# A change to a kernel

A Trainium2 kernel in Tile for eight cores. Each change is traced through the code before it is run; then its result is given, and at the end why.

## The inputs

From the reference program:

~~~python
D_MODEL = 1024
BATCH = 1
SEQ = 1024
DEPTH = 2
CHUNK = 64
Q_BLOCK = 128
RMS_EPS = 1e-6
ROPE_BASE = 10000.0
RET_HEADS = 8
RET_QK_DIM = D_MODEL // RET_HEADS
RET_V_DIM = 2 * RET_QK_DIM
RET_QK_WIDTH = RET_HEADS * RET_QK_DIM
RET_WIDTH = RET_HEADS * RET_V_DIM
RET_IN = 2 * RET_QK_WIDTH + 2 * RET_WIDTH
MLA_HEADS = 8
MLA_NOPE = 128
MLA_ROPE = 64
MLA_V = 128
MLA_WIDTH = MLA_HEADS * MLA_V
Q_LORA = 384
KV_LORA = 256
MLA_IN = Q_LORA + MLA_WIDTH
kernel_name = 'yoco_retention_mla_sandwich'
_drawn_inputs = setup_float32
def setup_float32(seed: int = 0) -> dict:
    key = jax.random.key(0)
    ks = jax.random.split(key, 20)
    n_a = DEPTH // 2
    n_b = DEPTH - n_a
    f32 = jnp.float32
    def w(k, shape, fan_in):
        return jax.random.normal(k, shape, f32) * (fan_in ** -0.5)
    def gain(k, shape):
        return 1.0 + 0.02 * jax.random.normal(k, shape, f32)
    return {
        'x': jax.random.normal(ks[0], (BATCH, SEQ, D_MODEL), f32),
        'g_pre_a': gain(ks[1], (n_a, D_MODEL)),
        'w_in_a': w(ks[2], (n_a, D_MODEL, RET_IN), D_MODEL),
        'gn_gain_a': gain(ks[3], (n_a, RET_WIDTH)),
        'w_out_a': w(ks[4], (n_a, RET_WIDTH, D_MODEL), RET_WIDTH),
        'g_post_a': gain(ks[5], (n_a, D_MODEL)),
        'g_kv': gain(ks[6], (D_MODEL,)),
        'w_kv_a': w(ks[7], (D_MODEL, KV_LORA + MLA_ROPE), D_MODEL),
        'g_kv_lat': gain(ks[8], (KV_LORA,)),
        'w_uk': w(ks[9], (KV_LORA, MLA_HEADS * MLA_NOPE), KV_LORA),
        'w_uv': w(ks[10], (KV_LORA, MLA_WIDTH), KV_LORA),
        'g_pre_b': gain(ks[11], (n_b, D_MODEL)),
        'w_in_b': w(ks[12], (n_b, D_MODEL, MLA_IN), D_MODEL),
        'g_q_lat': gain(ks[13], (n_b, Q_LORA)),
        'w_uq': w(ks[14], (n_b, Q_LORA, MLA_HEADS * (MLA_NOPE + MLA_ROPE)), Q_LORA),
        'w_out_b': w(ks[15], (n_b, MLA_WIDTH, D_MODEL), MLA_WIDTH),
        'g_post_b': gain(ks[16], (n_b, D_MODEL)),
    }
def setup_float32(seed=0):
    import zlib
    import numpy as np
    out = dict(_drawn_inputs(seed))
    spreads = {}
    factors = {'gn_gain_a': 3.107,
     'g_post_a': 2.823,
     'g_kv': 3.754,
     'g_kv_lat': 3.33,
     'g_pre_b': 3.41,
     'g_q_lat': 5.023,
     'g_post_b': 4.973}
    for name, (base, spread) in spreads.items():
        noise = np.random.default_rng([zlib.crc32(name.encode()), seed]).standard_normal(out[name].shape)
        drawn = base * np.exp(spread * noise) if base else spread * noise
        out[name] = __import__('jax').numpy.asarray(drawn.astype(out[name].dtype))
    for name, factor in factors.items():
        out[name] = (out[name] * factor).astype(out[name].dtype)
    return out
def setup_inputs():
    return {k: jnp.asarray(v).astype(jnp.bfloat16) for k, v in setup_float32(0).items()}
~~~

## The kernel

This version passes the check below.

~~~python
import numpy as np
import ml_dtypes
import concourse.bass as bass
from concourse import mybir
from concourse.kernels.custom_comms.mesh import (
    tile_mesh_alltoall_device,
)
from concourse.libnrt import (
    PhysicalAddress,
    get_dma_mask_from_physical,
    logical_to_physical_core_id,
)
F32 = mybir.dt.float32
BF = mybir.dt.bfloat16
F16 = mybir.dt.float16
ALU = mybir.AluOpType
ACT = mybir.ActivationFunctionType
AX = mybir.AxisListType
GROUPS = [list(range(8))]
EPS = 1e-6
def input_shard_spec():
    return {}
def _tables():
    S, P = 1024, 128
    pos = np.arange(S, dtype=np.float64)
    log_g = np.log(1.0 - np.exp2(-5.0 - np.arange(8, dtype=np.float64)))
    m = np.arange(P)[:, None]
    n = np.arange(P)[None, :]
    loc = np.arange(P) - 64.0
    qs = np.exp(log_g[:, None] * loc[None])[:, :, None]
    ks = np.exp(-log_g[:, None] * loc[None])[:, :, None] * 128.0 ** -0.5
    g128 = np.broadcast_to(np.exp(128.0 * log_g)[:, None, None], (8, P, 1))
    pad = np.zeros((8, P, 5))
    dm = np.where(m // 64 > n // 64, 0.0, 1.0)[None] * np.where(
        (m > n)[None], np.exp(2.0 * log_g[:, None, None] * (m - n)[None]), 1.0)
    inv = 10000.0 ** (-np.arange(32, dtype=np.float64) / 32)
    ang = pos[:, None] * inv[None]
    cos, sin = np.cos(ang), np.sin(ang)
    kcs = np.concatenate([cos, cos, sin, sin], 1).reshape(8, P, 128)
    qt = np.concatenate([cos, cos, -sin, sin], 1).reshape(8, P, 128).transpose(0, 2, 1)
    percore = np.concatenate([dm, kcs, qt], 2).astype(np.float32)
    scales = np.concatenate([qs, ks, g128, pad], 2).astype(np.float32)
    inv = 10000.0 ** (-np.arange(64, dtype=np.float64) / 64)
    ang = pos[:, None] * inv[None]
    rt = np.stack([np.cos(ang), np.sin(ang)], 1).reshape(8, P, 2, 64).transpose(1, 0, 2, 3)
    rt = np.ascontiguousarray(rt).astype(np.float16)
    ident = np.eye(P)
    msk = np.where((m // 64 < n // 64), -1e30, 0.0)
    cst = np.concatenate([ident, msk], 1).astype(ml_dtypes.bfloat16)
    return percore, scales, rt, cst, ident.astype(np.float16)
def gather0(tc, dsts, srcs):
    def phys(lg, node):
        return logical_to_physical_core_id(lg, node, trn_type="TRN2")
    route = get_dma_mask_from_physical
    with tc.collective(replica_groups=GROUPS, shared_outs=dsts, sems=len(dsts)) as cc:
        for arm in tc.SwitchCoreId([mybir.EngineType.Pool], n=256):
            rank = arm.logical % 8
            node = arm.node_id_4 & 1
            base = arm.logical - rank
            if rank:
                to = phys(base, node)
                pa = PhysicalAddress.from_phys(to)
                for d, s, sem in zip(dsts, srcs, cc.sems):
                    cc.remote_dma(d[:, rank - 1], s, remote_sem=sem, pid=pa.pnc, routing_id=pa.rid,
                                  dma_engine_mask=route(arm.pa.phys, to))
            else:
                cc.wait_entry_barrier(synchronizes=dsts)
                n = sum(bin(route(phys(base + r, node), arm.pa.phys)).count("1") for r in range(1, 8))
                for d, sem in zip(dsts, cc.sems):
                    cc.wait_inc(sem, n, acquire=[d])
def kernel(tc, ins, outs):
    nc = tc.nc
    out = outs[0]
    percore, scales, rt, cst, id16 = _tables()
    NPC = percore.shape[2]
    d_pc = nc.inline_tensor(percore, name="percore_tab")
    d_sc = nc.inline_tensor(scales, name="scale_tab")
    d_rt = nc.inline_tensor(rt, name="ret_rope_tab")
    d_cst = nc.inline_tensor(cst, name="ident_mask_tab")
    d_id = nc.inline_tensor(id16, name="ident_half_tab")
    pid = nc.sync.partition_id()
    wp_cm = tc.sbuf_pool(name="w", bufs=1)
    ap_cm = tc.sbuf_pool(name="act", bufs=2)
    sp_cm = tc.sbuf_pool(name="small", bufs=4)
    xp_cm = tc.sbuf_pool(name="xp", bufs=1)
    wp, ap_, sp, xp = wp_cm.__enter__(), ap_cm.__enter__(), sp_cm.__enter__(), xp_cm.__enter__()
    x2 = ins["x"][0]
    wia = ins["w_in_a"][0]
    xo = wp.tile([128, 1024], BF, name="xo")
    xs = [wp.tile([128, 1024], BF, name=f"x{j}", tag=f"x{j}") for j in range(8)]
    cstt = wp.tile([128, 256], BF, name="cstt")
    ident, mask = cstt[:, 0:128], cstt[:, 128:256]
    idh = wp.tile([128, 128], F16, name="idh")
    pc = wp.tile([128, NPC], F32, name="pc")
    psc = wp.tile([128, 8], F32, name="psc")
    rtt = wp.tile([128, 8, 2, 64], F16, name="rtt")
    gpa = wp.tile([128, 8], BF, name="gpa")
    wraw = [wp.tile([128, 4, 768], BF, name=f"wraw{k}", tag=f"wr{k}") for k in range(2)]
    def load_win(a, n):
        rows = wia[a * 128:(a + n) * 128, :].rearrange("(k p) c -> p k c", p=128)
        if n == 1:
            for lo, nb, b0, c in ((256, 3, 1, 256), (0, 6, 0, 128)):
                nc.sync.dma_start(
                    out=wraw[a // 4][:, a % 4, lo:lo + 2 * c].rearrange("p (b c) -> p b c", b=2),
                    in_=rows.rearrange("p k (b c) -> p (k b) c", b=nb)[:, b0:b0 + 2, bass.ds(pid * c, c)])
        else:
            for lo, src, c in ((256, 2048, 256), (512, 4096, 256), (0, 0, 128), (128, 1024, 128)):
                nc.sync.dma_start(out=wraw[a // 4][:, a % 4:a % 4 + n, lo:lo + c], in_=rows[:, :, src:src + 8 * c][:, :, bass.ds(pid * c, c)])
    def load_x(j, eng=nc.sync):
        eng.dma_start(out=xs[j][:], in_=x2[j * 128:(j + 1) * 128, :])
    nc.scalar.dma_start(out=cstt[:], in_=d_cst[:, :])
    load_x(0, nc.scalar)
    load_x(1, nc.scalar)
    g8 = wp.tile([8, 128], BF, name="g8")
    nc.scalar.dma_start(out=g8[:], in_=ins["g_pre_a"][0].rearrange("(k p) -> k p", p=128))
    for a, n in ((0, 1), (1, 1), (2, 2), (4, 3), (7, 1)):
        load_win(a, n)
    nc.sync.dma_start(out=psc[:], in_=d_sc[bass.ds(pid, 1)].squeeze(0))
    load_x(2)
    load_x(3)
    nc.sync.dma_start(out=idh[:], in_=d_id[:, :])
    nc.sync.dma_start(out=rtt[:], in_=d_rt[:, :, :, :])
    load_x(4)
    nc.sync.dma_start(out=pc[:], in_=d_pc[bass.ds(pid, 1)].squeeze(0))
    for j in range(5, 8):
        load_x(j)
    nc.sync.dma_start(out=xo[:], in_=x2[bass.ds(pid * 128, 128), :])
    gng = wp.tile([128, 2], BF, name="gng")
    gkv = wp.tile([128, 8], BF, name="gkv")
    gpb = wp.tile([128, 8], BF, name="gpb")
    gql = wp.tile([128, 3], BF, name="gql")
    gkl = wp.tile([128, 2], BF, name="gkl")
    gpoa = wp.tile([128, 1024], BF, name="gpoa")
    gpob = wp.tile([128, 1024], BF, name="gpob")
    with nc.allow_non_contiguous_dma(reason="gains by partition"):
        nc.sync.dma_start(out=gng[:], in_=ins["gn_gain_a"][0][bass.ds(pid * 256, 256)].rearrange("(k p) -> p k", p=128))
    with nc.allow_non_contiguous_dma(reason="gains by partition"):
        nc.sync.dma_start(out=gkv[:], in_=ins["g_kv"].rearrange("(k p) -> p k", p=128))
        nc.sync.dma_start(out=gpb[:], in_=ins["g_pre_b"][0].rearrange("(k p) -> p k", p=128))
    wka = wp.tile([128, 8, 320], BF, name="wka")
    nc.sync.dma_start(out=wka[:], in_=ins["w_kv_a"].rearrange("(k p) c -> p k c", p=128))
    wib3 = ins["w_in_b"][0].rearrange("(k p) c -> p k c", p=128)
    wibq = wp.tile([128, 8, 384], BF, name="wibq")
    nc.sync.dma_start(out=wibq[:], in_=wib3[:, :, 0:384])
    wuq = wp.tile([128, 3, 8, 192], BF, name="wuq")
    nc.sync.dma_start(out=wuq[:], in_=ins["w_uq"][0].rearrange("(k p) (h c) -> p k h c", p=128, h=8))
    woa = [xp.tile([128, 4, 1024], BF, name=f"woa{k}") for k in range(4)]
    for k in range(4):
        nc.sync.dma_start(out=woa[k][:], in_=ins["w_out_a"][0][k * 512:(k + 1) * 512, :].rearrange("(k p) c -> p k c", p=128))
    with nc.allow_non_contiguous_dma(reason="gains by partition"):
        nc.sync.dma_start(out=gql[:], in_=ins["g_q_lat"][0].rearrange("(k p) -> p k", p=128))
        nc.sync.dma_start(out=gkl[:], in_=ins["g_kv_lat"].rearrange("(k p) -> p k", p=128))
    nc.sync.dma_start(out=gpoa[:], in_=ins["g_post_a"][0:1, :].to_broadcast([128, 1024]))
    wibg = wp.tile([128, 8, 1024], BF, name="wibg")
    wuk, wuv, wob = [], [], []
    def late_loads():
        for nm, lst, base in (("w_uk", wuk, 0), ("w_uv", wuv, 1)):
            t = wp.tile([128, 2, 1024], BF, name=nm, tag=f"wr{base}")
            nc.sync.dma_start(out=t[:], in_=ins[nm].rearrange("(a p) c -> p a c", p=128))
            lst.extend([t[:, 0, :], t[:, 1, :]])
    def later_loads(after):
        for a in range(2):
            hold(nc.sync.dma_start(out=wibg[:, 4 * a:4 * a + 4, :], in_=wib3[:, 4 * a:4 * a + 4, 384:1408]), after)
        for h in range(8):
            t = wp.tile([128, 1024], BF, name=f"wob{h}", tag=f"x{h}")
            d = nc.sync.dma_start(out=t[:], in_=ins["w_out_b"][0][h * 128:(h + 1) * 128, :])
            hold(d, after)
            wob.append(t)
        d = nc.sync.dma_start(out=gpob[:], in_=ins["g_post_b"][0:1, :].to_broadcast([128, 1024]))
        hold(d, after)
    def hold(d, after):
        tc.add_manual_dep(d.ins, after.ins.name, mybir.DependencyInfo(mybir.DependencyClass.Sync, mybir.DependencyReason.DATA), reason="load after exchange")
    neghalf = wp.tile([128, 8], F32, name="neghalf")
    nc.gpsimd.memset(neghalf[:], -0.5)
    def rsqrt(o, i):
        return nc.gpsimd.tensor_tensor(out=o, in0=i, in1=neghalf[:, 0:1], op=ALU.pow)
    def rsqrt_of(o, i, c, tag, op=ALU.add):
        m = sp.tile([128, 1], F32, name="m" + tag)
        if op == ALU.add and not isinstance(c, float):
            nc.gpsimd.tensor_tensor(out=m[:], in0=i, in1=c, op=op)
        else:
            nc.gpsimd.tensor_scalar(out=m[:], in0=i, scalar1=c, scalar2=None, op0=op)
        return rsqrt(o, m[:])
    gnf = wp.tile([128, 2], F32, name="gnf")
    r8 = wp.tile([128, 8], F32, name="r8")
    sq8 = wp.tile([128, 8], F32, name="sq8")
    sk8 = wp.tile([128, 8], F32, name="sk8")
    rh8 = wp.tile([128, 8], F32, name="rh8")
    ss8 = wp.tile([128, 8], F32, name="ss8")
    ms8 = wp.tile([128, 8], F32, name="ms8")
    ms4 = wp.tile([128, 8], F32, name="ms4")
    def stats(j0, j1):
        c = slice(j0, j1)
        for j in range(j0, j1):
            junk = ap_.tile([128, 1024], BF, name="junk", bufs=1)
            if j in (2, 3):
                nc.vector.scalar_tensor_tensor(out=junk[:], in0=xs[j][:], scalar=1.0, in1=xs[j][:], op0=ALU.mult, op1=ALU.mult, accum_out=ss8[:, j:j + 1])
            else:
                nc.scalar.activation(out=junk[:], in_=xs[j][:], func=ACT.Square, accum_out=ss8[:, j:j + 1])
        nc.vector.tensor_scalar(out=ms8[:, c], in0=ss8[:, c], scalar1=1.0 / 1024, scalar2=EPS, op0=ALU.mult, op1=ALU.add)
        nc.gpsimd.tensor_tensor(out=r8[:, c], in0=ms8[:, c], in1=neghalf[:, c], op=ALU.pow)
        nc.vector.tensor_scalar(out=sq8[:, c], in0=r8[:, c], scalar1=psc[:, 0:1], scalar2=None, op0=ALU.mult)
        nc.vector.tensor_scalar(out=sk8[:, c], in0=r8[:, c], scalar1=psc[:, 1:2], scalar2=None, op0=ALU.mult)
        nc.vector.tensor_scalar(out=ms4[:, c], in0=ms8[:, c], scalar1=4.0, scalar2=None, op0=ALU.mult)
        nc.vector.tensor_scalar(out=rh8[:, c], in0=r8[:, c], scalar1=0.5, scalar2=None, op0=ALU.mult)
    win = [xp.tile([128, 768], F16, name=f"win{k}") for k in range(8)]
    ysend = wp.tile([128, 8, 256], F16, name="ysend")
    yin = wp.tile([128, 8, 256], F16, name="yin")
    ps_cm = tc.psum_pool(name="ps", bufs=1)
    pp = ps_cm.__enter__()
    BUFS = {"A": 2, "B": 1, "C": 2, "D": 1, "E": 1, "F": 1}
    def bank(shape, dt, name, tag):
        return pp.tile(shape, dt, name=name, tag=tag, bufs=BUFS[tag])
    if True:
        xT, pqk, pvg, ev, Rs = {}, {}, {}, {}, {}
        def transposes(j):
            p = bank([128, 8, 128], BF, "xTp", "C")
            for k in range(8):
                mm = nc.tensor.transpose(p[:, k, :], xs[j][:, k * 128:(k + 1) * 128], ident)
            xT[j] = xp.tile([128, 8, 128], BF, name=f"xT{j % 4}", tag=f"xT{j % 4}")
            (nc.scalar.copy if j >= 5 else nc.vector.tensor_copy)(out=xT[j][:], in_=p[:])
            return mm
        def alloc(j):
            pqk[j] = bank([128, 256], F32, "pqk", "E" if j == 1 else "B")
            pvg[j] = bank([128, 512], F32, "pvg", "A")
        def project(j, k, part):
            if part >= 2:
                c = slice(256 * (part - 2), 256 * (part - 1))
                return nc.tensor.matmul(pvg[j][:, c], lhsT=xT[j][:, k, :], rhs=win[k][:, 256 * (part - 1):256 * part], start=(k == 0), stop=(k == 7))
            if part == 0:
                return nc.tensor.matmul(pqk[j][:], lhsT=xT[j][:, k, :], rhs=win[k][:, 0:256], start=(k == 0), stop=(k == 7))
            else:
                nc.tensor.matmul(pvg[j][:], lhsT=xT[j][:, k, :], rhs=win[k][:, 256:768], start=(k == 0), stop=(k == 7))
        qrs = {}
        def evac(j):
            if j < 2:
                evac_vg(j)
                evac_qk(j)
            else:
                evac_qk(j)
                evac_vg(j)
        def evac_qk(j):
            qk = ap_.tile([128, 2, 2, 64], F16, name="qk")
            nc.scalar.activation(out=qk[:, 0].rearrange("p a b -> p (a b)"), in_=pqk[j][:, 0:128], func=ACT.Copy, scale=sq8[:, j:j + 1])
            nc.scalar.activation(out=qk[:, 1].rearrange("p a b -> p (a b)"), in_=pqk[j][:, 128:256], func=ACT.Copy, scale=sk8[:, j:j + 1])
            evac_rope(j, qk)
        def evac_vg(j):
            v = ap_.tile([128, 256], F16, name="v", bufs=4)
            nc.scalar.activation(out=v[:], in_=pvg[j][:, 0:256], func=ACT.Copy, scale=r8[:, j:j + 1])
            th = ap_.tile([128, 256], F16, name="th")
            nc.scalar.activation(out=th[:], in_=pvg[j][:, 256:512], func=ACT.Tanh, scale=rh8[:, j:j + 1])
            u = ap_.tile([128, 256], F32, name="u", bufs=4)
            nc.vector.scalar_tensor_tensor(out=u[:], in0=th[:], scalar=1.0, in1=pvg[j][:, 256:512], op0=ALU.add, op1=ALU.mult)
            ev[j] = (v, u)
        def evac_rope(j, qk):
            t1 = ap_.tile([128, 2, 2, 64], F16, name="t1")
            t2 = ap_.tile([128, 2, 2, 64], F16, name="t2")
            qr = ap_.tile([128, 2, 2, 64], F16, name="qr", bufs=4)
            cosb = rtt[:, j, 0:1, :].to_broadcast([128, 4, 64])
            sinb = rtt[:, j, 1:2, :].to_broadcast([128, 4, 64])
            f4 = "p a b c -> p (a b) c"
            nc.vector.tensor_tensor(out=t1[:].rearrange(f4), in0=qk[:].rearrange(f4), in1=cosb, op=ALU.mult)
            nc.vector.tensor_tensor(out=t2[:].rearrange(f4), in0=qk[:].rearrange(f4), in1=sinb, op=ALU.mult)
            nc.vector.tensor_tensor(out=qr[:, :, 0], in0=t1[:, :, 0], in1=t2[:, :, 1], op=ALU.subtract)
            nc.vector.tensor_tensor(out=qr[:, :, 1], in0=t1[:, :, 1], in1=t2[:, :, 0], op=ALU.add)
            qrs[j] = qr
        ph = {}
        def phase1(j):
            qr = qrs[j]
            qkTp = bank([128, 2, 128], F16, "qkTp", "C")
            for a in range(2):
                nc.tensor.transpose(qkTp[:, a, :], qr[:, a].rearrange("p a b -> p (a b)"), idh[:])
            qkT = ap_.tile([128, 2, 128], F16, name="qkT")
            (nc.scalar.copy if j >= 5 else nc.vector.tensor_copy)(out=qkT[:], in_=qkTp[:])
            ph[j] = qkT
        def phase1b(j):
            (v, u), qr = ev[j], qrs[j]
            qkT = ph[j]
            sT = bank([128, 128], F32, "sT", "D" if j < 7 else "B")
            mm = nc.tensor.matmul(sT[:], lhsT=qkT[:, 1, :], rhs=qkT[:, 0, :], start=True, stop=True)
            if j < 7:
                R = bank([128, 256], F32, "R", "F")
                if j > 0:
                    nc.tensor.matmul(R[:], lhsT=idh[:], rhs=Rs[j][:], start=True, stop=False)
                nc.tensor.matmul(R[:], lhsT=qr[:, 1].rearrange("p a b -> p (a b)"), rhs=v[:], start=(j == 0), stop=True)
                Rs[j + 1] = ap_.tile([128, 256], F16, name="Rsb")
                nc.scalar.activation(out=Rs[j + 1][:], in_=R[:], func=ACT.Copy, scale=psc[:, 2:3])
            PT = ap_.tile([128, 128], F16, name="PT")
            nc.vector.tensor_tensor(out=PT[:], in0=sT[:], in1=pc[:, 0:128], op=ALU.mult)
            ph[j] = (qkT, PT)
            return mm
        def phase2(j):
            v, u = ev[j]
            qkT, PT = ph[j]
            O = bank([128, 256], F32, "O", "E" if j < 7 else "A")
            if j > 0:
                nc.tensor.matmul(O[:], lhsT=qkT[:, 0, :], rhs=Rs[j][:], start=True, stop=False)
            mm = nc.tensor.matmul(O[:], lhsT=PT[:], rhs=v[:], start=(j == 0), stop=True)
            st = sp.tile([128, 6], F32, name="st")
            nc.vector.bn_stats(out=st[:], in_=O[:])
            mv = sp.tile([128, 2], F32, name="mv")
            nc.vector.bn_aggr(out=mv[:], in_=st[:])
            ve = sp.tile([128, 1], F32, name="ve")
            nc.vector.tensor_scalar(out=ve[:], in0=mv[:, 1:2], scalar1=EPS, scalar2=ms4[:, j:j + 1], op0=ALU.add, op1=ALU.mult)
            rs = sp.tile([128, 1], F32, name="rs")
            pw = rsqrt(rs[:], ve[:])
            def fold(eng, i):
                w_, g_ = ((wka, gkv), (wibq, gpb))[i // 8]
                k = i % 8
                return eng.tensor_scalar(out=w_[:].bitcast(F16)[:, k, :], in0=w_[:, k, :], scalar1=g_[:, k:k + 1], scalar2=None, op0=ALU.mult)
            if 1 <= j < 5:
                for i in range(3):
                    hold(fold(nc.gpsimd, 4 * (j - 1) + i) if j < 4 or i < 2 else fold(nc.vector, 14), pw)
                hold(fold(nc.vector, 4 * (j - 1) + 3), pw)
            z1 = ap_.tile([128, 256], F32, name="z1")
            nc.vector.scalar_tensor_tensor(out=z1[:], in0=O[:], scalar=mv[:, 0:1], in1=u[:], op0=ALU.subtract, op1=ALU.mult)
            ph[j] = (z1, rs)
            return mm
        def phase3(j):
            z1, rs = ph[j]
            z = ap_.tile([128, 256], F16, name="z")
            zs[j] = nc.scalar.activation(out=z[:], in_=z1[:], func=ACT.Copy, scale=rs[:])
            yTp = bank([128, 2, 128], F16, "yTp", "C")
            for a in range(2):
                mm = nc.tensor.transpose(yTp[:, a, :], z[:, a * 128:(a + 1) * 128], idh[:])
            if 3 <= j < 6:
                for a in range(2):
                    nc.scalar.activation(out=ysend[:, j, a * 128:(a + 1) * 128], in_=yTp[:, a, :], func=ACT.Copy, scale=gnf[:, a:a + 1])
                return mm
            nc.vector.tensor_tensor(out=ysend[:, j, :].rearrange("p (a n) -> p a n", a=2), in0=yTp[:], in1=gng[:].unsqueeze(2).to_broadcast([128, 2, 128]), op=ALU.mult)
            return mm
        wla, wlb = wka[:].bitcast(F16), wibq[:].bitcast(F16)
        aq = xp.tile([128, 384], F32, name="aq")
        ak = xp.tile([128, 320], F32, name="ak")
        sx = sp.tile([128, 1], F32, name="sx")
        xoT = xp.tile([128, 8, 128], BF, name="xoT")
        def x_transposes():
            p = bank([128, 8, 128], BF, "xoTp", "C")
            for k in range(8):
                nc.tensor.transpose(p[:, k, :], xo[:, k * 128:(k + 1) * 128], ident)
            nc.scalar.copy(out=xoT[:], in_=p[:])
            junk = ap_.tile([128, 1024], BF, name="junk", bufs=1)
            nc.scalar.activation(out=junk[:], in_=xo[:], func=ACT.Square, accum_out=sx[:])
        zs = {}
        xmm = [(n, wl, acc, k) for n, wl, acc in ((320, wla, ak), (384, wlb, aq)) for k in range(8)]
        xps = {}
        def x_part(count, after):
            for i in range(count):
                n, wl, acc, k = xmm.pop(0)
                if k == 0:
                    xps[n] = bank([128, n], F32, "pa", "F" if n == 320 else "D")
                mm = nc.tensor.matmul(xps[n][:], lhsT=xoT[:, k, :], rhs=wl[:, k, :], start=(k == 0), stop=(k == 7))
                if i == 0:
                    hold(mm, after)
                xps["last"] = mm
                if k == 7:
                    hold(nc.scalar.copy(out=acc[:], in_=xps[n][:]), zs[7])
        wqr = wp.tile([128, 3, 8, 128], BF, name="wqr")
        warm = wp.tile([128, 512], BF, name="warm")
        nc.vector.memset(warm[:], 0.0)
        pwarm = bank([128, 512], F32, "pwarm", "F")
        def warmers(n, after=None, w=512):
            pwarm = bank([128, 512], F32, "pwarm", "F")
            for i in range(n):
                mm = nc.tensor.matmul(pwarm[:, 0:w], lhsT=warm[:, 0:128], rhs=warm[:, 0:w], start=True, stop=True)
                if i == 0 and after is not None:
                    hold(mm, after)
        warmers(7)
        transposes(0)
        tr = transposes(1)
        pg8 = bank([128, 8], BF, "pg8", "D")
        nc.tensor.transpose(pg8[:], g8[:], ident[0:8, 0:8])
        nc.vector.tensor_copy(out=gpa[:], in_=pg8[:])
        warmers(4, tr)
        stats(0, 2)
        alloc(0)
        alloc(1)
        for k in range(8):
            nc.vector.tensor_scalar(out=win[k][:], in0=wraw[k // 4][:, k % 4, :], scalar1=gpa[:, k:k + 1], scalar2=None, op0=ALU.mult)
            for j in range(2):
                project(j, k, 1)
                mm = project(j, k, 0)
            if k < 3:
                warmers(2, mm, 256)
        transposes(2)
        stats(2, 4)
        transposes(3)
        evac(0)
        def late(j):
            if j == 3:
                late_loads()
                for a in range(3):
                    nc.vector.tensor_copy(out=wqr[:, a, :, 0:64], in_=wuq[:, a, :, 128:192])
                    nc.vector.tensor_copy(out=wqr[:, a, :, 64:96], in_=wuq[:, a, :, 160:192])
                    nc.vector.tensor_copy(out=wqr[:, a, :, 96:128], in_=wuq[:, a, :, 128:160])
            if j == 2:
                x_transposes()
        def proj(j, part):
            for k in range(8):
                project(j, k, part)
        for j in range(5):
            phase1(j)
            evac(j + 1)
            alloc(j + 2)
            proj(j + 2, 1)
            phase1b(j)
            if j == 1:
                nc.vector.tensor_copy(out=gnf[:], in_=gng[:])
            if j in (0, 1):
                stats(2 * j + 4, 2 * j + 6)
            proj(j + 2, 0)
            phase2(j)
            if j > 0:
                phase3(j - 1)
            if j + 4 < 8:
                transposes(j + 4)
            late(j)
        phase1(5)
        evac(6)
        alloc(7)
        proj(7, 0)
        phase1b(5)
        proj(7, 2)
        evac_qk(7)
        phase2(5)
        phase1(6)
        phase3(4)
        proj(7, 3)
        phase1(7)
        phase1b(6)
        phase2(6)
        evac_vg(7)
        phase1b(7)
        phase3(5)
        phase3(6)
        last = phase2(7)
        mm7 = phase3(7)
        x_part(5, last)
        x_part(11, mm7)
        warmers(11, xps["last"], 256)
    tile_mesh_alltoall_device(tc, yin[:], ysend[:], replica_groups=GROUPS)
    gf = wp.tile([128, 5], F32, name="gf")
    nc.vector.tensor_copy(out=gf[:, 0:3], in_=gql[:])
    nc.vector.tensor_copy(out=gf[:, 3:5], in_=gkl[:])
    ones = wp.tile([128, 128], F16, name="ones")
    nc.gpsimd.memset(ones[:], 1.0)
    tT = xp.tile([128, 8, 128], F16, name="tT", tag="xT0")
    h1 = wp.tile([128, 1024], F16, name="h1")
    def quarters(mm, gain, tag, each=None):
        s4 = sp.tile([128, 3, 4], F32, name="s4" + tag)
        t = []
        for qd in range(4):
            c = slice(qd * 256, (qd + 1) * 256)
            py = bank([128, 256], F32, "py", "AABD"[qd])
            mm(py, c)
            tt = ap_.tile([128, 256], F16, name="tt" + tag, bufs=4)
            jk = ap_.tile([128, 512], BF, name="jk")
            def squares():
                nc.scalar.activation(out=jk[:, 0:256], in_=py[:], func=ACT.Square, scale=1.0 / 32, accum_out=s4[:, 0, qd:qd + 1])
            if each is None:
                squares()
            nc.vector.tensor_tensor(out=tt[:], in0=py[:], in1=gain[:, c], op=ALU.mult)
            if each is not None:
                squares()
            t.append(tt)
            if each is not None:
                each(qd, c, tt, s4)
        return t, s4
    def y_scale(ssum, tag):
        r2 = sp.tile([128, 1], F32, name="r" + tag)
        rsqrt_of(r2[:], ssum, EPS, "2" + tag)
        return r2
    def residual(t, r2, res, dst, after=None):
        for qd in range(4):
            c = slice(qd * 256, (qd + 1) * 256)
            i = nc.vector.scalar_tensor_tensor(out=dst[:, c], in0=t[qd][:], scalar=r2[:], in1=res[:, c], op0=ALU.mult, op1=ALU.add)
            if after is not None:
                hold(i, after)
    wgh = wibg[:].bitcast(F16)
    def mm_a(py, c):
        for kt in range(16):
            mm = nc.tensor.matmul(py[:], lhsT=yin[:, kt // 2, (kt % 2) * 128:(kt % 2 + 1) * 128],
                                  rhs=woa[kt // 4][:, kt % 4, c], start=(kt == 0), stop=(kt == 15))
            if not wob:
                later_loads(mm)
    plq = bank([128, 384], F32, "plq", "E")
    plk = bank([128, 320], F32, "plk", "F")
    last_lat = []
    def lat_part(qd, c, tt, s4):
        p = bank([128, 2, 128], F16, "tTp", "C")
        for a in range(2):
            nc.tensor.transpose(p[:, a, :], tt[:, a * 128:(a + 1) * 128], idh[:])
        k2 = slice(2 * qd, 2 * qd + 2)
        nc.vector.tensor_copy(out=tT[:, k2, :], in_=p[:])
        for pl, wl in ((plq, wlb), (plk, wla)):
            for k in (2 * qd, 2 * qd + 1):
                last_lat.append(nc.tensor.matmul(pl[:], lhsT=tT[:, k, :], rhs=wl[:, k, :], start=(k == 0), stop=(k == 7)))
        jk = ap_.tile([128, 512], BF, name="jk")
        nc.scalar.activation(out=jk[:, 0:256], in_=tt[:], func=ACT.Square, scale=(EPS / 1024) ** 0.5, accum_out=s4[:, 1, qd:qd + 1])
        if qd < 2:
            for k in range(4 * qd, 4 * qd + 4):
                nc.vector.tensor_scalar(out=wgh[:, k, :], in0=wibg[:, k, :], scalar1=gpb[:, k:k + 1], scalar2=None, op0=ALU.mult)
        jv = ap_.tile([128, 256], BF, name="jv")
        nc.vector.scalar_tensor_tensor(out=jv[:], in0=tt[:], scalar=2 * EPS / 1024, in1=xo[:, c], op0=ALU.mult, op1=ALU.mult, accum_out=s4[:, 2, qd:qd + 1])
    t, s4 = quarters(mm_a, gpoa, "a", lat_part)
    s1 = sp.tile([128, 3], F32, name="s1a")
    nc.vector.reduce_sum(out=s1[:, 0:1], in_=s4[:, 0, :], axis=AX.X)
    r2 = y_scale(s1[:, 0:1], "a")
    nc.vector.reduce_sum(out=s1[:, 1:3], in_=s4[:, 1:3, :], axis=AX.X)
    sxe = sp.tile([128, 1], F32, name="sxe")
    nc.vector.tensor_scalar(out=sxe[:], in0=sx[:], scalar1=EPS / 1024, scalar2=EPS * EPS, op0=ALU.mult, op1=ALU.add)
    lk = ap_.tile([128, 320], F16, name="lk", bufs=1)
    lq = ap_.tile([128, 384], F16, name="lq", bufs=1)
    lq_i = nc.vector.scalar_tensor_tensor(out=lq[:], in0=plq[:], scalar=r2[:], in1=aq[:], op0=ALU.mult, op1=ALU.add)
    lk_i = nc.vector.scalar_tensor_tensor(out=lk[:], in0=plk[:], scalar=r2[:], in1=ak[:], op0=ALU.mult, op1=ALU.add)
    e1 = sp.tile([128, 1], F32, name="e1")
    nc.gpsimd.tensor_scalar(out=e1[:], in0=s1[:, 1:2], scalar1=r2[:], scalar2=s1[:, 2:3], op0=ALU.mult, op1=ALU.add)
    em = sp.tile([128, 1], F32, name="em")
    nc.gpsimd.tensor_scalar(out=em[:], in0=e1[:], scalar1=r2[:], scalar2=sxe[:], op0=ALU.mult, op1=ALU.add)
    def keep_warm(n, after):
        p = bank([128, 256], F32, "pwarm", "B")
        for i in range(n):
            mm = nc.tensor.matmul(p[:], lhsT=warm[:, 0:128], rhs=warm[:, 0:256], start=True, stop=True)
            if i == 0:
                hold(mm, after)
    lat = wp.tile([128, 6, 128], F16, name="lat")
    def norm_scale(src, n, tag):
        jk = ap_.tile([128, 512], BF, name="jk")
        s2 = sp.tile([128, 1], F32, name="s" + tag)
        nc.scalar.activation(out=jk[:, 0:n], in_=src, func=ACT.Square, scale=n ** -0.5, accum_out=s2[:])
        r = sp.tile([128, 1], F32, name="r" + tag)
        return r, rsqrt_of(r[:], s2[:], em[:], "v" + tag)
    def diag(r, tag, after=None):
        dg = ap_.tile([128, 128], F16, name="dg" + tag, bufs=1)
        i = nc.vector.tensor_scalar(out=dg[:], in0=idh[:], scalar1=r[:], scalar2=None, op0=ALU.mult)
        if after is not None:
            hold(i, after)
        return dg
    def transposed(src, n, a0, g0, tag, dg=None, after=None):
        p = bank([128, n // 128, 128], F16 if dg is None else F32, "p" + tag, "C")
        for a in range(n // 128):
            if dg is None:
                mm = nc.tensor.transpose(p[:, a, :], src[:, a * 128:(a + 1) * 128], idh[:])
            else:
                mm = nc.tensor.matmul(p[:, a, :], lhsT=src[:, a * 128:(a + 1) * 128], rhs=dg[:], start=True, stop=True)
                hold(mm, after)
        if dg is None:
            i = nc.vector.tensor_tensor(out=lat[:, a0:a0 + n // 128, :], in0=p[:], in1=gf[:, g0:g0 + n // 128].unsqueeze(2).to_broadcast([128, n // 128, 128]), op=ALU.mult)
        else:
            for a in range(n // 128):
                i = nc.scalar.activation(out=lat[:, a0 + a, :], in_=p[:, a, :], func=ACT.Copy, scale=gf[:, g0 + a:g0 + a + 1])
        return mm, i
    keep_warm(3, last_lat[-1])
    rq, pwq = norm_scale(lq[:], 384, "q")
    mm, ev_k = transposed(lk[:, 0:256], 256, 0, 3, "k")
    rk, pwk = norm_scale(lk[:, 0:256], 256, "k")
    kr = ap_.tile([128, 64], F16, name="kr")
    a1 = ap_.tile([128, 64], F32, name="a1")
    a2 = ap_.tile([128, 64], F32, name="a2")
    hold(nc.vector.tensor_tensor(out=a1[:], in0=lk[:, 256:320], in1=pc[:, 128:192], op=ALU.mult), ev_k)
    hold(nc.vector.tensor_tensor(out=a2[:], in0=lk[:, 256:320], in1=pc[:, 192:256], op=ALU.mult), ev_k)
    nc.vector.tensor_tensor(out=kr[:, 0:32], in0=a1[:, 0:32], in1=a2[:, 32:64], op=ALU.subtract)
    nc.vector.tensor_tensor(out=kr[:, 32:64], in0=a1[:, 32:64], in1=a2[:, 0:32], op=ALU.add)
    r1 = sp.tile([128, 1], F32, name="r1")
    hold(rsqrt_of(r1[:], em[:], 1.0 / EPS, "1", ALU.mult), pwk)
    xp_cm.__exit__(None, None, None)
    lp_cm = tc.sbuf_pool(name="lp", bufs=1, reuse_waits="tile")
    lp = lp_cm.__enter__()
    u2 = lp.tile([128, 8, 128], F16, name="u2")
    ks = lp.tile([128, 8, 2, 128], F16, name="ks")
    ki = lp.tile([128, 8, 2, 128], F16, name="ki")
    qst = lp.tile([128, 2, 8, 128], F16, name="qs")
    qit = lp.tile([128, 2, 8, 128], F16, name="qi")
    qs2, qi = [qst[:, a] for a in range(2)], [qit[:, a] for a in range(2)]
    vs = lp.tile([128, 8, 128], F16, name="vs")
    vi = lp.tile([128, 8, 128], F16, name="vi")
    os_ = lp.tile([128, 8, 128], F16, name="os_")
    oi = lp.tile([128, 8, 128], F16, name="oi")
    every = [t[:].rearrange("p r a n -> p (r a n)").bitcast(BF)[:, 0:1792].rearrange("p (r c) -> p r c", r=7) for t in (ks, qst, ki, qit)]
    dgq = diag(rq, "q")
    dgk = diag(rk, "k")
    rbp = bank([128, 128], F32, "rb", "C")
    rb_mm = nc.tensor.matmul(rbp[:], lhsT=ones[:], rhs=dgk[:], start=True, stop=True)
    rbk = ap_.tile([128, 128], F32, name="rbk", bufs=1)
    rb_done = nc.vector.tensor_copy(out=rbk[:], in_=rbp[:])
    pk = []
    for hf in range(2):
        pk.append(bank([128, 4, 128], F32, "pk", "A"))
        for h in range(4):
            for a in range(2):
                mm = nc.tensor.matmul(pk[hf][:, h, :], lhsT=wuk[a][:, (hf * 4 + h) * 128:(hf * 4 + h + 1) * 128], rhs=lat[:, a, :], start=(a == 0), stop=(a == 1))
        if hf == 0:
            mm, ev_lat = transposed(lq[:], 384, 3, 0, "q", dgq, mm)
    hold(rb_mm, mm)
    lat_mm = rb_mm
    def v_part(hf, tag, after):
        pv = bank([128, 4, 128], F32, "pv", tag)
        for a in range(2):
            v_mm = nc.tensor.matmul(pv[:], lhsT=lat[:, a, :], rhs=wuv[a][:, hf * 512:(hf + 1) * 512], start=(a == 0), stop=(a == 1))
            hold(v_mm, after)
        return v_mm, nc.scalar.activation(out=vs[:, hf * 4:hf * 4 + 4, :], in_=pv[:], func=ACT.Copy, scale=rk[:])
    def k_evac(hf):
        h4 = slice(hf * 4, hf * 4 + 4)
        return nc.vector.tensor_tensor(out=ks[:, h4, 0, :], in0=pk[hf][:], in1=rbk[:].unsqueeze(1).to_broadcast([128, 4, 128]), op=ALU.mult)
    i = k_evac(0)
    dr1 = diag(r1, "1", i)
    krp = bank([128, 128], F32, "krp", "C")
    for a in range(2):
        hold(nc.tensor.matmul(krp[a * 64:(a + 1) * 64, :], lhsT=kr[:], rhs=dr1[:], start=True, stop=True), rb_mm)
    hold(k_evac(1), i)
    nc.scalar.copy(out=lat[:, 2, :], in_=krp[:])
    kv_done = nc.vector.tensor_copy(out=ks[:, :, 1, :], in_=lat[:, 2:3, :].to_broadcast([128, 8, 128]))
    for slot, tags, wt in ((1, "EB", wqr), (0, "FD", wuq)):
        for hf in range(2):
            h4 = slice(hf * 4, hf * 4 + 4)
            pq = bank([128, 4, 128], F32, "pq", tags[hf])
            for h in range(4):
                for a in range(3):
                    qm = nc.tensor.matmul(pq[:, h, :], lhsT=wt[:, a, hf * 4 + h, 0:128], rhs=lat[:, 3 + a, :], start=(a == 0), stop=(a == 2))
            if slot:
                rope_i = nc.vector.tensor_tensor(out=qs2[1][:, h4], in0=pq[:], in1=pc[:, 256:384].unsqueeze(1).to_broadcast([128, 4, 128]), op=ALU.mult)
            else:
                ev_q = (nc.vector.tensor_copy if hf else nc.scalar.copy)(out=qs2[0][:, h4], in_=pq[:])
    v_mm, i = v_part(0, "A", qm)
    v_mm, i = v_part(1, "A", qm)
    pairs = [(ki[:].rearrange("p r a n -> p r (a n)"), ks[:].rearrange("p r a n -> p r (a n)")), (qi[1], qs2[1]), (qi[0], qs2[0]), (vi[:], vs[:])]
    with tc.collective(replica_groups=GROUPS, shared_outs=[d for d, _ in pairs], sems=4) as cc:
        incs = [cc.remote_dma_broadcast_einops(d, a, remote_sem=sem, rearrange="R P S F -> S P R F") for (d, a), sem in zip(pairs, cc.sems)]
        for (d, _), sem, inc in zip(pairs, cc.sems, incs):
            cc.wait_inc(sem, inc, acquire=[d])
    dr12 = ap_.tile([128, 128], F16, name="dr12", bufs=1)
    hold(nc.vector.tensor_scalar(out=dr12[:], in0=idh[:], scalar1=r1[:], scalar2=r2[:], op0=ALU.mult, op1=ALU.mult), kv_done)
    hn = wp.tile([128, 8, 128], F16, name="hn")
    for hf in range(2):
        k4 = slice(hf * 4, hf * 4 + 4)
        hnp = bank([128, 4, 128], F32, "hnp", "C")
        for k in range(4):
            kk = hf * 4 + k
            hold(nc.tensor.matmul(hnp[:, k, :], lhsT=xo[:, kk * 128:(kk + 1) * 128], rhs=dr1[:], start=True, stop=False), v_mm)
            hn_mm = nc.tensor.matmul(hnp[:, k, :], lhsT=t[kk // 2][:, (kk % 2) * 128:(kk % 2 + 1) * 128], rhs=dr12[:], start=False, stop=True)
        hn_i = (nc.vector.tensor_copy if hf else nc.scalar.copy)(out=hn[:, k4], in_=hnp[:])
    residual(t, r2, xo, h1, rope_i)
    def gate(h, tag, after):
        pg = bank([128, 128], F32, "pg", tag)
        for k in range(8):
            mm = nc.tensor.matmul(pg[:], lhsT=wgh[:, k, h * 128:(h + 1) * 128], rhs=hn[:, k, :], start=(k == 0), stop=(k == 7))
            if k == 0:
                hold(mm, after)
        th2 = ap_.tile([128, 128], F16, name="th2")
        nc.scalar.activation(out=th2[:], in_=pg[:], func=ACT.Tanh, scale=0.5)
        nc.vector.scalar_tensor_tensor(out=u2[:, h], in0=th2[:], scalar=1.0, in1=pg[:], op0=ALU.add, op1=ALU.mult)
    SC = 192.0 ** -0.5
    negone = wp.tile([128, 1], F32, name="negone")
    nc.vector.memset(negone[:], -1.0)
    nb = no = 0
    sct, ptt = {}, {}
    def scores(j):
        nonlocal nb
        if j == 0:
            return scores01()
        blocks = []
        m2 = sp.tile([128, 2], F32, name="mx2")
        for b in range(0, j + 1, 4):
            e = min(b + 4, j + 1)
            sc = bank([128, 4, 128], F32, "sc", "ABAD"[nb % 4])
            nb += 1
            last = e == j + 1
            nc.tensor.matmul(sc[:, 0:e - b, :], lhsT=qi[0][:, j, :], rhs=ki[:, b:e, 0, :], start=True, stop=False)
            nc.tensor.matmul(sc[:, 0:e - b, :], lhsT=qi[1][:, j, :], rhs=ki[:, b:e, 1, :], start=False, stop=not last)
            if last:
                mm = nc.tensor.matmul(sc[:, j - b, :], lhsT=ident, rhs=mask, start=False, stop=True)
            nc.vector.reduce_max(out=m2[:, b // 4:b // 4 + 1], in_=sc[:, 0:e - b, :], axis=AX.XY)
            blocks.append((b, e, sc))
        nm = sp.tile([128, 1], F32, name="nm")
        if len(blocks) == 2:
            nc.vector.tensor_scalar(out=nm[:], in0=m2[:, 0:1], scalar1=m2[:, 1:2], scalar2=-SC, op0=ALU.max, op1=ALU.mult)
        else:
            nc.vector.tensor_scalar(out=nm[:], in0=m2[:, 0:1], scalar1=-SC, scalar2=None, op0=ALU.mult)
        sct[j] = (blocks, nm)
        return mm
    def scores01():
        nonlocal nb
        sc = bank([128, 4, 128], F32, "sc", "ABAD"[nb % 4])
        nb += 1
        m2 = sp.tile([128, 2], F32, name="mx2")
        for j, b in ((0, 0), (1, 1)):
            nc.tensor.matmul(sc[:, b:b + j + 1, :], lhsT=qi[0][:, j, :], rhs=ki[:, 0:j + 1, 0, :], start=True, stop=False)
            nc.tensor.matmul(sc[:, b:b + j + 1, :], lhsT=qi[1][:, j, :], rhs=ki[:, 0:j + 1, 1, :], start=False, stop=False)
            mm = nc.tensor.matmul(sc[:, b + j, :], lhsT=ident, rhs=mask, start=False, stop=True)
        for j, b in ((0, 0), (1, 1)):
            nc.vector.reduce_max(out=m2[:, j:j + 1], in_=sc[:, b:b + j + 1, :], axis=AX.XY)
        nm = sp.tile([128, 2], F32, name="nm2")
        nc.vector.tensor_scalar(out=nm[:], in0=m2[:], scalar1=-SC, scalar2=None, op0=ALU.mult)
        sct[0] = (sc, nm)
        return mm
    def softmax01():
        sc, nm = sct[0]
        sm = sp.tile([128, 2], F32, name="sm")
        Pt = ap_.tile([128, 8, 128], F16, name="Pt", bufs=3)
        ri = sp.tile([128, 2], F32, name="ri2")
        for j, b in ((0, 0), (1, 1)):
            nc.scalar.activation(out=Pt[:, b:b + j + 1, :], in_=sc[:, b:b + j + 1, :], func=ACT.Exp, scale=SC, bias=nm[:, j:j + 1], accum_out=sm[:, j:j + 1])
        nc.vector.reciprocal(out=ri[:], in_=sm[:])
        for j, b in ((0, 0), (1, 1)):
            nc.vector.tensor_scalar(out=Pt[:, b:b + j + 1, :], in0=Pt[:, b:b + j + 1, :], scalar1=ri[:, j:j + 1], scalar2=0.5, op0=ALU.mult, op1=ALU.mult)
        ptt[0] = ([(0, 3, sc)], Pt, None)
    def softmax(j):
        if j == 0:
            return softmax01()
        blocks, nm = sct[j]
        sm = sp.tile([128, 2], F32, name="sm")
        Pt = ap_.tile([128, 8, 128], F16, name="Pt", bufs=3)
        for b, e, sc in blocks:
            nc.scalar.activation(out=Pt[:, b:e, :], in_=sc[:, 0:e - b, :], func=ACT.Exp, scale=SC, bias=nm[:], accum_out=sm[:, b // 4:b // 4 + 1])
        ri = sp.tile([128, 1], F32, name="ri")
        if len(blocks) == 2:
            s1 = sp.tile([128, 1], F32, name="s1")
            nc.gpsimd.tensor_tensor(out=s1[:], in0=sm[:, 0:1], in1=sm[:, 1:2], op=ALU.add)
            nc.gpsimd.tensor_tensor(out=ri[:], in0=s1[:], in1=negone[:], op=ALU.pow)
        else:
            nc.vector.reciprocal(out=ri[:], in_=sm[:, 0:1])
        if j < 3:
            nc.vector.tensor_scalar(out=Pt[:, 0:j + 1, :], in0=Pt[:, 0:j + 1, :], scalar1=ri[:], scalar2=0.5, op0=ALU.mult, op1=ALU.mult)
            ptt[j] = (blocks, Pt, None)
            return
        dp = ap_.tile([128, 128], F16, name="dp")
        nc.gpsimd.tensor_scalar(out=dp[:], in0=idh[:], scalar1=ri[:], scalar2=0.5, op0=ALU.mult, op1=ALU.mult)
        ptt[j] = (blocks, Pt, dp)
    def transp(j):
        blocks, Pt, dp = ptt[j]
        PTs = ap_.tile([128, 8, 128], F16, name="PTs")
        for b, e, _ in blocks:
            ptp = bank([128, 4, 128], F16, "ptp", "C")
            for i in range(b, e):
                mm = nc.tensor.transpose(ptp[:, i - b, :], Pt[:, i, :], idh[:])
            (nc.scalar.copy if b and j < 7 else nc.vector.tensor_copy)(out=PTs[:, b:e], in_=ptp[:, 0:e - b])
        ptt[j] = (PTs, dp)
        return mm
    def values(j):
        nonlocal no
        PTs, dp = ptt[j]
        oT = bank([128, 2, 128], F32, "oT", "FE"[no % 2])
        no += 1
        if j == 0:
            for d, b, e in ((0, 0, 1), (1, 1, 3)):
                for i in range(b, e):
                    mm = nc.tensor.matmul(oT[:, d, :], lhsT=vi[:, i - b, :], rhs=PTs[:, i, :], start=(i == b), stop=(i == e - 1))
            nc.scalar.copy(out=os_[:, 0:2, :], in_=oT[:])
            return mm
        if j >= 3:
            nc.tensor.matmul(oT[:, 1, :], lhsT=ones[:], rhs=dp[:], start=True, stop=True)
        for i in range(j + 1):
            mm = nc.tensor.matmul(oT[:, 0, :], lhsT=vi[:, i, :], rhs=PTs[:, i, :], start=(i == 0), stop=(i == j))
        if j >= 3:
            ob = ap_.tile([128, 2, 128], F32, name="ob")
            nc.scalar.copy(out=ob[:], in_=oT[:])
            nc.gpsimd.tensor_tensor(out=os_[:, j, :], in0=ob[:, 0, :], in1=ob[:, 1, :], op=ALU.mult)
        else:
            nc.scalar.copy(out=os_[:, j, :], in_=oT[:, 0, :])
        return mm
    for h in range(2):
        gate(h, "EF"[h], hn_mm)
    order = [0, 3, 7, 6, 5, 4, 2]
    NT = len(order)
    scores(order[0])
    last_s = scores(order[1])
    softmax(order[0])
    gate(2, "E", last_s)
    for n in range(NT + 1):
        if n + 2 < NT:
            scores(order[n + 2])
        if n + 1 < NT:
            softmax(order[n + 1])
        if n < NT:
            last_o = transp(order[n])
        if n > 0:
            last_o = values(order[n - 1])
        if n in (3, 5):
            gate(3 + (n > 3), "C", last_o)
    for h in (5, 6, 7):
        gate(h, "ABA"[h - 5], last_o)
    keep_warm(6, last_o)
    tile_mesh_alltoall_device(tc, oi[:], os_[:], replica_groups=GROUPS)
    res = wp.tile([128, 1024], BF, name="res")
    yT = ap_.tile([128, 8, 128], F16, name="yT", bufs=1)
    for hf in range(2):
        h4 = slice(hf * 4, hf * 4 + 4)
        nc.vector.tensor_tensor(out=yT[:, h4], in0=oi[:, h4], in1=u2[:, h4], op=ALU.mult)
    def mm_b(py, c):
        for h in range(8):
            nc.tensor.matmul(py[:], lhsT=yT[:, h, :], rhs=wob[h][:, c], start=(h == 0), stop=(h == 7))
    t, s4 = quarters(mm_b, gpob, "z")
    s1 = sp.tile([128, 1], F32, name="s1z")
    nc.vector.reduce_sum(out=s1[:], in_=s4[:, 0, :], axis=AX.X)
    residual(t, y_scale(s1[:], "z"), h1, res)
    qs = [slice(qd * 256, (qd + 1) * 256) for qd in range(4)]
    gather0(tc, every, [res[:, c] for c in qs])
    for hf in range(2):
        hc = slice(hf * 512, (hf + 1) * 512)
        nc.scalar.dma_start(out=out[0][0:128, hc], in_=res[:, hc])
    for qd, c in enumerate(qs):
        nc.sync.dma_start(out=out[0][128:1024, c].rearrange("(r p) f -> p r f", p=128), in_=every[qd])
    for cm in (ps_cm, lp_cm, sp_cm, ap_cm, wp_cm):
        cm.__exit__(None, None, None)
~~~

## The check

Each version is built for the chip and then run in the instruction-level simulator with its race detector on. The run must end, and the outputs must be finite and agree with the reference within bounds. A version can fail by a data race, a semaphore race, a deadlock, NaN or inf, wrong values, a read of memory that it has not written, or a refusal by the build. The simulator fills memory that was never written with NaN and refuses most reads of bytes that still belong to an earlier tile. Tile gives a tile its slot at its first write; tiles of one tag take their slots in the order in which the code first writes them, while other ready work may be reordered; a deadlock over slots is found when the kernel is built.

## Change 1, to the kernel above

~~~diff
--- before.py
+++ after.py
@@ -470,8 +470,8 @@
         r2 = sp.tile([128, 1], F32, name="r" + tag)
         rsqrt_of(r2[:], ssum, EPS, "2" + tag)
         return r2
-    def residual(t, r2, res, dst, after=None):
-        for qd in range(4):
+    def residual(t, r2, res, dst, after=None, qds=range(4)):
+        for qd in qds:
             c = slice(qd * 256, (qd + 1) * 256)
             i = nc.vector.scalar_tensor_tensor(out=dst[:, c], in0=t[qd][:], scalar=r2[:], in1=res[:, c], op0=ALU.mult, op1=ALU.add)
             if after is not None:
@@ -551,6 +551,7 @@
                 i = nc.scalar.activation(out=lat[:, a0 + a, :], in_=p[:, a, :], func=ACT.Copy, scale=gf[:, g0 + a:g0 + a + 1])
         return mm, i
     keep_warm(3, last_lat[-1])
+    keep_warm(4, last_lat[-1])
     rq, pwq = norm_scale(lq[:], 384, "q")
     mm, ev_k = transposed(lk[:, 0:256], 256, 0, 3, "k")
     rk, pwk = norm_scale(lk[:, 0:256], 256, "k")
@@ -579,26 +580,32 @@
     every = [t[:].rearrange("p r a n -> p (r a n)").bitcast(BF)[:, 0:1792].rearrange("p (r c) -> p r c", r=7) for t in (ks, qst, ki, qit)]
     dgq = diag(rq, "q")
     dgk = diag(rk, "k")
-    rbp = bank([128, 128], F32, "rb", "C")
-    rb_mm = nc.tensor.matmul(rbp[:], lhsT=ones[:], rhs=dgk[:], start=True, stop=True)
-    rbk = ap_.tile([128, 128], F32, name="rbk", bufs=1)
-    rb_done = nc.vector.tensor_copy(out=rbk[:], in_=rbp[:])
     pk = []
     for hf in range(2):
         pk.append(bank([128, 4, 128], F32, "pk", "A"))
         for h in range(4):
             for a in range(2):
-                mm = nc.tensor.matmul(pk[hf][:, h, :], lhsT=wuk[a][:, (hf * 4 + h) * 128:(hf * 4 + h + 1) * 128], rhs=lat[:, a, :], start=(a == 0), stop=(a == 1))
+                m = nc.tensor.matmul(pk[hf][:, h, :], lhsT=wuk[a][:, (hf * 4 + h) * 128:(hf * 4 + h + 1) * 128], rhs=lat[:, a, :], start=(a == 0), stop=(a == 1))
+                if hf == 1:
+                    hold(m, mm)
+        mm = m
         if hf == 0:
+            keep_warm(1, mm)
             mm, ev_lat = transposed(lq[:], 384, 3, 0, "q", dgq, mm)
+    rbp = bank([128, 128], F32, "rb", "C")
+    rb_mm = nc.tensor.matmul(rbp[:], lhsT=ones[:], rhs=dgk[:], start=True, stop=True)
+    rbk = ap_.tile([128, 128], F32, name="rbk", bufs=1)
+    rb_done = nc.vector.tensor_copy(out=rbk[:], in_=rbp[:])
     hold(rb_mm, mm)
-    lat_mm = rb_mm
     def v_part(hf, tag, after):
         pv = bank([128, 4, 128], F32, "pv", tag)
         for a in range(2):
             v_mm = nc.tensor.matmul(pv[:], lhsT=lat[:, a, :], rhs=wuv[a][:, hf * 512:(hf + 1) * 512], start=(a == 0), stop=(a == 1))
             hold(v_mm, after)
-        return v_mm, nc.scalar.activation(out=vs[:, hf * 4:hf * 4 + 4, :], in_=pv[:], func=ACT.Copy, scale=rk[:])
+        vh = vs[:, hf * 4:hf * 4 + 4, :]
+        if hf:
+            return v_mm, nc.vector.tensor_scalar(out=vh, in0=pv[:], scalar1=rk[:], scalar2=None, op0=ALU.mult)
+        return v_mm, nc.scalar.activation(out=vh, in_=pv[:], func=ACT.Copy, scale=rk[:])
     def k_evac(hf):
         h4 = slice(hf * 4, hf * 4 + 4)
         return nc.vector.tensor_tensor(out=ks[:, h4, 0, :], in0=pk[hf][:], in1=rbk[:].unsqueeze(1).to_broadcast([128, 4, 128]), op=ALU.mult)
@@ -620,7 +627,7 @@
             if slot:
                 rope_i = nc.vector.tensor_tensor(out=qs2[1][:, h4], in0=pq[:], in1=pc[:, 256:384].unsqueeze(1).to_broadcast([128, 4, 128]), op=ALU.mult)
             else:
-                ev_q = (nc.vector.tensor_copy if hf else nc.scalar.copy)(out=qs2[0][:, h4], in_=pq[:])
+                ev_q = nc.scalar.copy(out=qs2[0][:, h4], in_=pq[:])
     v_mm, i = v_part(0, "A", qm)
     v_mm, i = v_part(1, "A", qm)
     pairs = [(ki[:].rearrange("p r a n -> p r (a n)"), ks[:].rearrange("p r a n -> p r (a n)")), (qi[1], qs2[1]), (qi[0], qs2[0]), (vi[:], vs[:])]
@@ -639,7 +646,8 @@
             hold(nc.tensor.matmul(hnp[:, k, :], lhsT=xo[:, kk * 128:(kk + 1) * 128], rhs=dr1[:], start=True, stop=False), v_mm)
             hn_mm = nc.tensor.matmul(hnp[:, k, :], lhsT=t[kk // 2][:, (kk % 2) * 128:(kk % 2 + 1) * 128], rhs=dr12[:], start=False, stop=True)
         hn_i = (nc.vector.tensor_copy if hf else nc.scalar.copy)(out=hn[:, k4], in_=hnp[:])
-    residual(t, r2, xo, h1, rope_i)
+    residual(t, r2, xo, h1, rope_i, (0, 1))
+    ra = (t, r2, xo, h1)
     def gate(h, tag, after):
         pg = bank([128, 128], F32, "pg", tag)
         for k in range(8):
@@ -780,6 +788,7 @@
     for h in (5, 6, 7):
         gate(h, "ABA"[h - 5], last_o)
     keep_warm(6, last_o)
+    residual(*ra, last_o, (2, 3))
     tile_mesh_alltoall_device(tc, oi[:], os_[:], replica_groups=GROUPS)
     res = wp.tile([128, 1024], BF, name="res")
     yT = ap_.tile([128, 8, 128], F16, name="yT", bufs=1)
~~~

### Trace

1. The diff, hunk by hunk.
   - `residual` gains `qds=range(4)`.
   - A second `keep_warm(4, last_lat[-1])`: one more `pwarm` tile on tag B, which has one slot.
   - The `rb` block (tag C, `rbk`) moves below the `pk` loop; the loop variable becomes `m`, the hf=1 matmuls get `hold(m, mm)`, a `keep_warm(1, mm)` is added, and `lat_mm` goes.
   - `v_part(1)` evacuates on Vector instead of Scalar.
   - Both `qs2[0]` halves are evacuated on Scalar.
   - `residual` for h1 is split: quarters 0,1 at the old place, quarters 2,3 after `keep_warm(6, last_o)`, held on `last_o`, through `ra = (t, r2, xo, h1)`.

2. `residual` signature. The call for `"z"` is `residual(t, y_scale(s1[:], "z"), h1, res)`, so `after=None` and `qds=range(4)`: unchanged. The call `(t, r2, xo, h1, rope_i, (0, 1))` binds six positions to six parameters. `residual(*ra, last_o, (2, 3))` expands to t, r2, xo, h1, last_o, (2, 3): also six. Columns written are 0..511 and then 512..1023, so h1 is covered once.

3. Warmers on tag B. In code order B holds `py` (qd=2), pwarm(3), pwarm(4), pwarm(1), then `pq` of slot 1, hf=1. Can the single slot form a cycle? The first pwarm needs `py` released by the multiply into `tt` and by the Square; both precede the latent matmuls. The second needs only the first one's PE matmuls. The third is held on the last `pk[0]` matmul, which needs `lat[:, 0:2]` and `wuk`, neither of which needs B. `pq` then follows. Operands `warm[:, 0:128]` and `warm[:, 0:256]` were memset early and live in `wp`. Output is 256 fp32, 1 KiB, inside one bank. No edge points back.

4. The `pk` loop by hand. On entry `mm` is the last transpose of `lk`.
   - hf=0: eight matmuls into `pk[0]`, no hold; `mm = m`. `keep_warm(1, mm)` holds on that. `transposed(lq, ..., dgq, mm)` holds its three matmuls on the same one and returns the third as `mm`.
   - hf=1: each of eight matmuls calls `hold(m, mm)` with `mm` still the q matmul, since `mm = m` comes only after the h loop. Then `mm` is the last `pk[1]` matmul.
   - After the loop, `hold(rb_mm, mm)` orders rb behind `pk[1]`.

   No instruction holds on itself or on a later one.

5. Does the q matmul ever wait for something behind `pk[1]`? It needs `dgq` (Vector, from `rq`, from `lq`), `lq`, and a C slot. C has two slots; the code order is now last `tTp`, `pk`-transpose tile, q tile, rb, krp, hnp. The q tile takes the slot of the last `tTp`, freed by the copy into `tT`. Rb takes the `lk` tile's slot, freed by `ev_k`. Krp takes the q tile's slot, freed by three Scalar activations into `lat[:, 3..5]`, and its matmuls are held on `rb_mm`. The chain is pk0 → q → pk1 → rb → krp, with no return edge.

6. Accumulation flags in `pk`. Each head opens with `start=(a == 0)`; the Trainium skill's PSUM page says that such a matmul clears the written bits of the whole bank for the quadrants it writes. Would a hold let head h+1's first matmul slip between head h's pair? All eight of hf=1 carry the same hold and need `lat[:, 0:2]`, both halves written by one `ev_k`, and one `wuk` tile. They write one bank of one tile, where Tile keeps TensorE instructions in queue order, so each pair closes before the next start. Finished heads keep their data.

7. Moved names. `rbk` is read by `k_evac`, called below its new definition. `rb_mm` is read by `hold` on krp, also below. `lat_mm` has no reader anywhere in the printed lines. `rbk` is written whole, [128,128], before either `k_evac`.

8. Tag A: `pk[0]`, `pk[1]`, `pv0`, `pv1`, two slots. `pv0` needs `k_evac(0)`, which needs rb, which is held behind the last `pk[1]` matmul; `pv1` needs `k_evac(1)`. Neither of those needs a `pv`. The v matmuls are held on `qm`, which reads `lat[:, 3:6]`; that stands behind `pk[0]` but needs no `pv`.

9. `v_part(1)` on Vector: `in0=pv[:]` is one fp32 PSUM tensor, `rk` a [128,1] fp32 pointer scalar in SBUF, output fp16 SBUF. The skill's PSUM page limits Vector to one PSUM tensor input and does not count pointer scalars, so the operand is legal. `pv0` and `pv1` occupy different A banks, so Scalar and Vector do not share a bank. The scaling equals the old activation's Copy. `vs` halves 0..3 and 4..7 are disjoint, and the broadcast's reads depend on both writers.

10. `ev_q` on Scalar twice: F and D banks, read fp32, written fp16 to `qst[:, 0]` halves. The name `ev_q` has no later reader, so no hold loses its target.

11. Late quarters 2,3. Are their sources still alive after the attention? `t[2]`, `t[3]` are `tta` tiles in `ap_` with four slots, one per quarter; the next `tt` writes belong to `quarters(mm_b, gpob, "z")`, printed after this residual, so even a shared tag would wait for these reads. `r2` comes from one `y_scale("a")`; the next is `"z"`, later too. `xo` is its own `wp` tag; `wob` reuses `x0`..`x7`, not `xo`. `h1` is `wp`. None lie in `xp`, which was closed and reused by `lp`. The tuple captures `t` before it is rebound.

12. The hold on `last_o`. At n=7 `transp` is skipped and `values(order[6])` returns a PE matmul, j=2. It does not depend on h1, whose only reader is the final `residual` for `"z"`, which needs the second all-to-all. Vector work for gates 5 to 7 and this residual share a queue, but neither waits on the other, and the hold points backward. h1's reader covers columns 512..1023 after these writes by tracked dependencies.

13. Weighing. No step left a fault standing. The riskiest new access is the late read of `t[2]`, `t[3]` and `r2`, closed by the `"z"` tiles being written only after `residual(*ra, last_o, (2, 3))`. Next is the new chain through `hold(m, mm)`, closed by the C order in step 5. The version is expected to pass.

Verdict before the run: it passes the check (chance of passing: 90 in 100).

### Result

The version passed the check.

## Why change 1 passed

A near version deadlocked:

~~~text
concourse.bass_interp.DeadlockException: Deadlock detected!
Core 0, ins I-1239, InstMatmult from kernel.py::584 deadlocked waiting for instruction I-1268, InstMatmult from kernel.py::592 to start in instruction I-1239
Core 0, ins I-1241, InstTensorCopy from kernel.py::586 deadlocked waiting for instruction I-1239, InstMatmult from kernel.py::584 to complete in instruction I-1241
Core 0, ins I-1254, InstMatmult from kernel.py::545 deadlocked waiting for instruction I-1239, InstMatmult from kernel.py::584 to start in instruction I-1254
Core 0, ins I-1255, InstMatmult from kernel.py::545 deadlocked waiting for instruction I-1254, InstMatmult from kernel.py::545 to start in instruction I-1255
[cut]
~~~

From that version to this one:

~~~diff
--- before.py
+++ after.py
@@ -581,8 +581,4 @@
     dgq = diag(rq, "q")
     dgk = diag(rk, "k")
-    rbp = bank([128, 128], F32, "rb", "C")
-    rb_mm = nc.tensor.matmul(rbp[:], lhsT=ones[:], rhs=dgk[:], start=True, stop=True)
-    rbk = ap_.tile([128, 128], F32, name="rbk", bufs=1)
-    rb_done = nc.vector.tensor_copy(out=rbk[:], in_=rbp[:])
     pk = []
     for hf in range(2):
@@ -597,6 +593,9 @@
             keep_warm(1, mm)
             mm, ev_lat = transposed(lq[:], 384, 3, 0, "q", dgq, mm)
+    rbp = bank([128, 128], F32, "rb", "C")
+    rb_mm = nc.tensor.matmul(rbp[:], lhsT=ones[:], rhs=dgk[:], start=True, stop=True)
+    rbk = ap_.tile([128, 128], F32, name="rbk", bufs=1)
+    rb_done = nc.vector.tensor_copy(out=rbk[:], in_=rbp[:])
     hold(rb_mm, mm)
-    lat_mm = rb_mm
     def v_part(hf, tag, after):
         pv = bank([128, 4, 128], F32, "pv", tag)
~~~

The place most easily broken is the PE order of three groups: q matmuls, `pk[1]`, `rb`. The change adds `hold(m, mm)`, so `pk[1]` waits for the last q matmul, and `hold(rb_mm, mm)` makes `rb` wait for the last `pk[1]` matmul. What keeps this acyclic is that `rbp = bank([128, 128], F32, "rb", "C")` and its matmul now stand below the loop. Tiles of one tag are first written in code order, by the task's stated Tile rule, so on C the q tile comes before `rb`: `pk[0]`, q, `pk[1]`, `rb`.

In the near version the same block stands above the loop. The message gives I-1239 (`rb_mm`) waiting for I-1268 (a `pk` matmul, likely the last of `pk[1]`) to start, and I-1254, a q matmul in `transposed`, waiting for I-1239 to start. The code's `hold(m, mm)` supplies the missing edge, `pk[1]` behind q; the printed message is cut before that line. I-1241, the `rbk` copy, only waits on `rb_mm`.

The kernel before the change also had `rb` above and held on `pk[1]`; it was protected because `pk[1]` had no hold on q.

On a chip. No chip run of this version is shown, and a pass in the simulator leaves that open.

The trace in hindsight. The forecast was right. Steps 4 and 5 decided it: step 4 found that all eight hf=1 matmuls hold on the last q matmul, and step 5 listed the C order q tile, rb, krp and found no return edge. Step 11 left open whether the `tt` tiles share a tag; `name="tt" + tag` gives `tta` and `ttz`, so they share no slots. The pass settles, for the simulator, the doubts over the tag B warmers and the late half of the residual. No step rested on left-out lines.

To carry over. When a change adds a hold between two groups of matmuls, check every tile of the shared tag that is first written earlier in code and is itself held on the later group: code order and the two holds together must not close a ring.
